# A change to a kernel

A Trainium2 kernel in raw Bass. Each change is traced through the code before it is run; then its result is given, and at the end why.

## The inputs

From the reference program:

~~~python
D_MODEL = 1024
BATCH = 1
SEQ = 256
DEPTH = 2
HEAD_DIM = 64
HEADS_PER_GROUP = 8
DILATION_GROUPS = ((128, 1), (512, 4), (2048, 16))
N_GROUPS = len(DILATION_GROUPS)
N_ATTN_HEADS = N_GROUPS * HEADS_PER_GROUP
QKV_WIDTH = N_ATTN_HEADS * HEAD_DIM
ATTN_OUT = HEADS_PER_GROUP * HEAD_DIM
CONV_WIDTH = D_MODEL
CONV_K = 3
D_FF = ((8 * D_MODEL // 3) + 127) // 128 * 128
IN_WIDTH = 3 * QKV_WIDTH + 3 * CONV_WIDTH + 2 * D_MODEL
NUM_BUCKETS = 32
MAX_DISTANCE = 2048
BLOCK = 128
N_SUB = 3
EPS = 1e-6
NEG_INF = -1e30
DEPTH_2 = 1
CHUNK = 64
N_HEADS = 16
N_KV_HEADS = 4
WINDOW = 128
WINDOW_CHUNKS = WINDOW // CHUNK
N_BUCKETS = 32
MAX_DISTANCE_2 = 128
LRU_WIDTH = D_MODEL
LRU_BLOCKS = 16
LRU_BLOCK = LRU_WIDTH // LRU_BLOCKS
CONV_WIDTH_2 = 4
LRU_C = 8.0
D_FF_2 = 2816
RMS_EPS = 1e-6
Q_W = N_HEADS * HEAD_DIM
KV_W = N_KV_HEADS * HEAD_DIM
IN_W = Q_W + 2 * KV_W + 2 * LRU_WIDTH
N_BRANCHES = 2
NEG_INF_2 = -1e30
_drawn_inputs = setup_inputs
def setup_inputs(seed=0):
    out = dict(first_inputs(seed))
    for name, value in second_inputs(seed + 1).items():
        if name != "x":
            out[name + "_2"] = value
    return out
def setup_inputs(seed=0):
    import zlib
    import numpy as np
    out = dict(_drawn_inputs(seed))
    spreads = {}
    factors = {'rg_a_b_2': 4.374, 'attn_sinks_2': 8.0, 'ffn2_post_g_2': 3.552}
    for name, (base, spread) in spreads.items():
        noise = np.random.default_rng([zlib.crc32(name.encode()), seed]).standard_normal(out[name].shape)
        drawn = base * np.exp(spread * noise) if base else spread * noise
        out[name] = __import__('jax').numpy.asarray(drawn.astype(out[name].dtype))
    for name, factor in factors.items():
        out[name] = (out[name] * factor).astype(out[name].dtype)
    return out
~~~

## The kernel

This version passes the check below. Parts that the changes do not touch are left out, as marked.

~~~python
import itertools
import math
from contextlib import ExitStack
import concourse.bass as bass
from concourse import mybir
F32 = mybir.dt.float32
F32R = mybir.dt.float32r
ALU = mybir.AluOpType
ACT = mybir.ActivationFunctionType
AX = mybir.AxisListType.X
P = 128
T = 256
D = 1024
KC = D // P
FF = 2816
UC = 256
# ... lines 17 to 19 left out
QKV = 1536
# ... lines 21 to 25 left out
BASE = [sum(UNITS[k] for k in STAGES[:s]) for s in range(len(STAGES))]
NORMS = len(STAGES)
STEPS = 16
SPREAD = ("c", "q", "g", "c", "q", "g", "c", "q", "g", "c", "ga", "g", "gc", "ga")
# ... lines 30 to 62 left out
            n = len(slot)
            if kind == "ffn" and k % 4 == 3 or kind != "ffn" and k == UNITS[kind] - 2:
                c = 3
            else:
                c = min(range(3), key=lambda q: free.get(q, -1))
            slot.append(c)
            prev.append(last.get(c, -1))
            last[c] = n
            free[c] = n + 3.5 if kind == "ffn" and k == LATE and s != 6 else n
            raws[n % 3] += 32 if is_up(s, k) else 16
            full.append(raws[n % 3])
    return slot, prev, full
SLOT, PREV, RAW_FULL = slot_tables()
def tick_of(hu):
# ... lines 77 to 82 stand in the diff
    phases = {0: (0, 8, 1, 8), 2: (3, 0, 3, 10), 3: (3, 10, 4, 8)}
    if s not in phases:
        return [None] * NG, [None] * NG
    p0, u0, p1, u1 = phases[s]
    units = [(p0, u) for u in range(u0, 12 if p1 > p0 else u1)] + [(p1, u) for u in range(u1 if p1 > p0 else 0)]
    units = iter(units)
    mid, end = [None] * NG, [None] * NG
    for i in range(1, NG):
        mid[i] = next(units)
        end[i] = next(units) if s == 0 and i in (4, 7) else None
    return mid, end
TWICE = [ada_no(*u) for u in ffn_ada(0)[1] if u]
def ada_full(n):
    return n + 2 - sum(k < n for k in TWICE)
# ... lines 97 to 128 left out
def build(nc, a, out):
    ctx = ExitStack()
    with ctx:
# ... lines 132 to 144 left out
        nl, nh = nn[:, 0, :, :], nn[:, 1, :, :]
# ... lines 146 to 149 left out
        f1 = sb("f1", [P, 512])
        f2 = sb("f2", [P, 512])
        f3 = sb("f3", [P, 512])
        cpad = sb("cpad", [P, 2, T + 4])
        oH1 = sb("oH1", [P, 4, T], F32R)
        oL1 = sb("oL1", [P, 4, T], F32R)
# ... lines 156 to 172 left out
            S = sb("S", [P, 2, 768], F32, r)
# ... lines 174 to 191 left out
        with ExitStack() as r:
            q1 = sb("q1", [P, 12, T], F32, r)
            k1 = sb("k1", [P, 12, T], F32, r)
            v1 = sb("v1", [P, 2, QKV], F32, r)
# ... lines 196 to 225 left out
        def gate_home2(kind, j):
            return f2 if kind == "gc" else f3 if j % 2 else f1
# ... lines 228 to 242 left out
        sg = f1[:, :].rearrange("p (t f) -> p t f", t=2)
        PA = ctx.enter_context(nc.psum_tensor("PA", [P, 1024], F32))
        PB = ctx.enter_context(nc.psum_tensor("PB", [P, 1024], F32))
        PC = ctx.enter_context(nc.psum_tensor("PC", [P, 2048], F32))
        prod = [PA[:, 0:512], PA[:, 512:1024], PC[:, 1536:2048]]
        both = [PA[:, :], PC[:, 0:1024], PC[:, 1024:2048]]
# ... lines 249 to 258 left out
        gate_hi = oH1[:, :, :].rearrange("p c t -> p (c t)")
        gate_lo = oL1[:, :, :].rearrange("p c t -> p (c t)")
# ... lines 261 to 271 left out
        hi_done, lo_done, unit_done = sem("hi_done"), sem("lo_done"), sem("unit_done")
# ... lines 273 to 283 left out
        v_done, qa_done, qk_done = sem("v_done"), sem("qa_done"), sem("qk_done")
# ... lines 285 to 288 left out
        cv_act, c32_done, cH_done = sem("cv_act"), sem("c32_done"), sem("cH_done")
        sg_done, m32_done = sem("sg_done"), sem("m32_done")
# ... lines 291 to 318 left out
        TAIL1 = [("ga", 0), ("ga", 1), ("ya", 0), ("gc", 0), ("yc", 0), ("gc", 1), ("yc", 1),
                 ("ga", 2), ("ga", 3), ("ya", 1), ("gc", 2), ("yc", 2), ("gc", 3), ("yc", 3)]
        TAIL2 = [(k, j) for j in range(4) for k in ("ga", "gc", "ya", "yc")]
        TAIL2 = TAIL2[:2] + TAIL2[4:5] + TAIL2[2:4] + TAIL2[5:]
        def tail_banks(tail, wide):
            n, out_ = 0, []
            for kind, j in tail:
                if kind == "ya" and wide:
                    out_.append(PC[:, 0:1024])
                else:
                    out_.append(prod[n % 3])
# ... lines 330 to 343 left out
        def d_ready(eng, s, t, h):
            if (t, h) == (1, 1):
                eng.wait_ge(unit_done, BASE[s] + UNITS[STAGES[s]])
# ... lines 347 to 350 left out
        def _(sp):
            def load(n, *srcs):
                if n >= 3:
                    sp.wait_ge(lo_done, n - 2)
                elif n == 1:
# ... lines 356 to 362 left out
            def load_ada(unit):
                if unit is None:
# ... lines 365 to 409 left out
            def mixer(s, l):
# ... lines 411 to 426 left out
                tail(s, TAIL_AT1, TAIL1,
                     {"ga": (win_v[l], 3 * QKV + 4 * D, UC), "ya": (wao_v[l], 0, 512),
                      "gc": (win_v[l], 3 * QKV + 3 * D, UC), "yc": (wco_v[l], 0, UC)}, wo_v[l], s + 1)
# ... lines 430 to 440 left out
            tail(7, TAIL_AT2 + 1, TAIL2[1:],
                 {"ga": (wgate2_v[0], D, UC), "ya": (wao2_v[0], 0, UC), "gc": (wgate2_v[0], 0, UC),
# ... lines 443 to 451 left out
        def _(gp):
# ... lines 453 to 457 left out
            gp.memset(cpad[:, :, 0:4], 0.0).then_inc(const_done, 1)
# ... lines 459 to 463 left out
            def load_gate(s):
                if s:
                    gp.wait_ge(x_done, x_ready(s - 1, 1, 1))
                if s < 6:
                    l, sub = divmod(s, 3)
# ... lines 469 to 498 left out
            for l in range(DEPTH):
                load_gate(3 * l + 1)
                for h in range(8):
                    load_bias(h, 1, (nl_done, (3 * l + 1) * 8 + 8) if h < 2 else (lg_done, l * STEPS + (2 * h - 2)))
# ... lines 503 to 515 left out
            for h in range(8):
                load_bias(h, 2, (nl_done, 7 * 8 + 8) if h < 2 else (lg_done, 2 * STEPS + 2 * h - 2))
            load_gate(8)
        @block.scalar
        def _(act):
            A = nc.scalar.activation
            def split(n):
                act.wait_ge(raw_full[n % 3], RAW_FULL[n])
                if PREV[n] >= 0:
                    act.wait_ge(unit_done, finished(PREV[n]))
                A(parts_of(n)[0], raw[:, n % 3, :], ACT.Copy).then_inc(hi_done, 1)
            def after(n):
                act.wait_ge(unit_done, finished(n))
            def ones_wide():
                A(ones_w[:, :], ident[:, :], ACT.Identity, scale=0.0, bias=1.0).then_inc(ones_rdy, 1)
            def gate_high(p):
                act.wait_ge(ada_used, ada_no(p, 11) + 1)
                A(gate_hi, acc[:, 2 * D:3 * D], ACT.Copy).then_inc(gate_h, 1)
            sums = itertools.count(1)
            def row_first(e, source, ready, k):
                E = STAT[e]
                ready(0)
                A(f2[:, :], source(0), ACT.Square, accum_out=rowsq[:, E, 0:1]).then_inc(sq_done, 1)
# ... lines 539 to 542 left out
            def row_second(e, source, ready, k):
                E = STAT[e]
                ready(1)
                A(f2[:, :], source(1), ACT.Square, accum_out=rowsq[:, E, 1:2]).then_inc(sq_done, 1)
# ... lines 547 to 563 left out
            def apply(Aq, t, between=None):
# ... lines 565 to 571 left out
                def evict(c):
                    return A(ub[:, c, :], PC[:, t * D + c * P:t * D + (c + 1) * P], ACT.Identity,
                             scale=gain[:, c:c + 1], bias=(z8 if shift is None else shift)[:, c:c + 1])
                def high(j):
                    who, count = evicted(Aq, t, j)
                    act.wait_ge(ua_done if who == "act" else ud_done, count)
                    A(nh[:, 2 * j:2 * j + 2, t * P:(t + 1) * P], ub[:, 2 * j:2 * j + 2, :], ACT.Copy)\
# ... lines 579 to 588 left out
                if between is not None:
# ... lines 590 to 597 left out
            def change(s, between, behind):
# ... lines 599 to 606 left out
                elif s == 5:
# ... lines 608 to 617 left out
                elif s == 6:
# ... lines 619 to 625 left out
                elif s == 7:
# ... lines 627 to 640 left out
            def ffn(s, fo):
                b = BASE[s]
                def silu(i, t):
                    if t:
                        after(b + up_unit(i, 1))
# ... lines 646 to 655 left out
                def hidden(i):
                    act.wait_ge(hT_done, (fo * NG + i) * 2 + 2)
                    if i > 1:
                        after(b + down_unit(i - 2))
                    A(by_tile(hid(cH, i)), turned(i), ACT.Copy).then_inc(hH_done, 2)
                def hidden_tile(i, t):
                    act.wait_ge(hT_done, (fo * NG + i) * 2 + t + 1)
                    A(by_tile(hid(cH, i))[:, t], turned(i)[:, t], ACT.Copy).then_inc(hH_done, 1)
# ... lines 664 to 688 left out
            def tick(blk, st0, s0, k, n=4):
                if 1 <= k <= n:
                    s = s0 + k - 1
                    np_, w = len(parts(blk, s)), width(s)
                    act.wait_ge(t_done, st0 + s + 1)
                    if s >= 1:
                        act.wait_ge(av_done, st0 + s)
                    A(pT[:, 0:np_ * w], PT[:, 0:np_ * w], ACT.Copy).then_inc(pt_done, 1)
                if k < n:
                    s = s0 + k
                    np_, w = len(parts(blk, s)), width(s)
                    act.wait_ge(lg_done, st0 + s + 1)
                    if blk == 1:
                        A(S[:, s % 2, 0:np_ * w], S[:, s % 2, 0:np_ * w], ACT.Exp,
                          bias=negm[:, s % 4, 0:1], accum_out=ssum[:, s % 4, 0:1]).then_inc(ex_done, 1)
                    else:
                        for e in range(2):
                            i = A(logits2(s)[:, e, :], logits2(s)[:, e, :], ACT.Exp,
                                  bias=negm[:, s % 4, e:e + 1], accum_out=ssum[:, s % 4, e:e + 1])
                        i.then_inc(ex_done, 1)
            def chunk_T(n, c, oH):
                act.wait_ge(ot_done, n + 1)
                A(oH[:, c, :], OT, ACT.Copy).then_inc(oh_done, 1)
            def tail(s, at, units, banks, to_gate, gbias, mH, m32, n0, per_chunk):
                b = BASE[s] + at
                for n, (kind, j) in enumerate(units):
# ... lines 715 to 719 left out
                    after(b + n)
                    if kind == "yc" and not last:
                        split(b + n + 3)
                    if kind in ("ga", "gc"):
                        dst = to_gate(kind, j)
                        if gbias is None:
                            A(dst[:, :], banks[n], ACT.Sigmoid).then_inc(sg_done, 1)
                        else:
                            for m in range(2):
                                c = gbias + (KC if kind == "ga" else 0) + 2 * j + m
                                i = A(dst[:, m * T:(m + 1) * T], banks[n][:, m * T:(m + 1) * T],
                                      ACT.Sigmoid, bias=vec[:, c:c + 1])
                            i.then_inc(sg_done, 1)
                    elif kind == "yc":
                        act.wait_ge(m32_done, n0 + j + 1)
                        A(mH[:, 2 * j:2 * j + 2, :].rearrange("p c t -> p (c t)"), m32[:, :], ACT.Copy)\
# ... lines 736 to 738 left out
                    elif kind != "yc":
# ... lines 740 to 787 left out
            def mixer(s, l):
                b = BASE[s]
                for n in range(6):
                    after(b + n)
                    if n % 2:
                        for t in range(2):
                            i = A(v1[:, t, n // 2 * 512:(n // 2 + 1) * 512], pair(1 - n // 2 % 2)[:, t * 512:(t + 1) * 512],
                                  ACT.Copy)
                        i.then_inc(v_done, 1)
                    split(b + n + 3)
                for n in range(12):
                    after(b + 6 + n)
                    A((k1 if n % 2 else q1)[:, n // 2 * 2:n // 2 * 2 + 2, :],
                      both[n % 3].rearrange("p (c e t) -> p c e t", c=2, e=2)[:, :, 1, :], ACT.Copy).then_inc(qa_done, 1)
                    split(b + 9 + n)
                    if n == 2:
                        gate_high(s)
                st0 = l * STEPS
                def conv_high(j):
                    act.wait_ge(c32_done, l * 4 + j + 1)
# ... lines 808 to 834 stand in the diff
                act.wait_ge(ol_done, 4 * l + 4)
                ones_wide()
            def ffn_between(s):
                def between():
                    split(BASE[s + 1] + 1)
                return between
            def wo_between(s):
                def between():
                    split(BASE[s + 1])
                    split(BASE[s + 1] + 1)
                return between
            def nothing():
                pass
            for l in range(DEPTH):
# ... lines 849 to 859 left out
            after(b + 1)
            A(k2[:, :, :].rearrange("p c t -> p (c t)"), prod[1], ACT.Copy).then_inc(kq_done, 1)
            split(b + 4)
            def queries(j, o):
                A(q2[:, 2 * j:2 * j + 2, :].rearrange("p c t -> p (c t)"), o, ACT.Copy, scale=HD ** -0.5)\
                    .then_inc(kq_done, 1)
            after(b + 2)
            queries(0, prod[2])
            split(b + 5)
            def gate2(dst, kind, j, o):
                for m in range(2):
                    c = V_BG + (KC if kind == "ga" else 0) + 2 * j + m
                    i = A(dst[:, m * T:(m + 1) * T], o[:, m * T:(m + 1) * T], ACT.Sigmoid, bias=vec[:, c:c + 1])
                i.then_inc(sg_done, 1)
# ... lines 874 to 884 left out
            def lru(j, stage):
                if stage == 0:
                    act.wait_ge(lru_v, 6 * j + 1)
                    A(lt, lw, ACT.Tanh, scale=-1.0)
                    A(ra, lw, ACT.Exp).then_inc(lru_a, 1)
                elif stage == 1:
                    act.wait_ge(lru_v, 6 * j + 3)
                    A(lt, lw, ACT.Sqrt).then_inc(lru_a, 1)
                else:
                    act.wait_ge(lru_v, 6 * j + 5)
                    A(cH[:, 2 * j:2 * j + 2, :].rearrange("p c t -> p (c t)"), lw, ACT.Copy).then_inc(cH_done, 1)
# ... lines 896 to 898 left out
            for hu in range(2 * len(SPREAD)):
                t, c, u = tick_of(hu), chunk_of(hu), hu // 2 - 1
                j, i = divmod(hu - 2, 6)
                if i == 4 and 0 <= j < 4:
                    after(b + 3 + u)
                    if j:
                        act.wait_ge(lru_v, 6 * j - 1)
                    A(gl, prod[(1, 0, 1, 0)[j]], ACT.Copy).then_inc(gc_done, 1)
                if t is not None:
                    tick(2, 32, 0, t, STEPS)
                if c is not None:
                    chunk_T(8 + c, c, oH2)
                if i == 5 and 0 <= j < 4:
                    gelu(j)
                if i == 3 and j >= 0:
# ... lines 914 to 920 stand in the diff
                if hu % 2 == 0 and u >= 0:
# ... lines 922 to 930 stand in the diff
                after(b + 16)
                gate2(f3, "ga", 1, prod[2])
                split(b + 19)
            tail(7, TAIL_AT2 + 3, TAIL2[3:], BANK2[3:], gate_home2, V_BG, mH2, m322, 8, last_chunks)
            change(7, wo_between(7), mixer_behind(8))
            ffn(8, 5)
            change(8, nothing, nothing)
        @block.vector
        def _(dve):
            V = nc.vector
            def split(n):
                dve.wait_ge(hi_done, n + 1)
                h, l = parts_of(n)
                V.tensor_tensor(l, raw[:, n % 3, :], h.bitcast(F32), ALU.subtract).then_inc(lo_done, 1)
            def low_part(n, half):
                h, l = parts_of(n)
                c = slice(half * 1024, (half + 1) * 1024)
                dve.wait_ge(hi_done, n + 1)
                i = V.tensor_tensor(l[:, c], raw[:, n % 3, c], h[:, c].bitcast(F32), ALU.subtract)
                if half:
# ... lines 951 to 953 left out
            def after(n):
                dve.wait_ge(unit_done, finished(n))
# ... lines 956 to 965 left out
            def ada(unit):
                if unit is None:
# ... lines 968 to 975 left out
            def mods(p):
                l, s = divmod(p, 3)
# ... lines 978 to 998 left out
            def normed(Aq, t):
# ... lines 1000 to 1003 left out
                elif Aq == 1:
# ... lines 1005 to 1008 left out
            def apply(Aq, t):
# ... lines 1010 to 1012 left out
                for c in range(4, KC):
                    src = PC[:, t * D + c * P:t * D + (c + 1) * P]
                    if shift is None:
# ... lines 1016 to 1023 left out
            def lows(Aq, t, pairs):
                ub = norm_tiles(Aq)[1]
                for j in pairs:
                    dve.wait_ge(nh_done, Aq * 8 + t * 4 + j + 1)
                    V.tensor_tensor(nl[:, 2 * j:2 * j + 2, t * P:(t + 1) * P], ub[:, 2 * j:2 * j + 2, :],
                                    nh[:, 2 * j:2 * j + 2, t * P:(t + 1) * P].bitcast(F32), ALU.subtract)\
                        .then_inc(nl_done, 1)
            def add_gated(s, t, halves=(0, 1)):
                for h in halves:
# ... lines 1033 to 1035 left out
                    V.tensor_tensor(f1[:, :], PC[:, t * D + h * 512:t * D + (h + 1) * 512],
                                    gate_b[:, h * 512:(h + 1) * 512], ALU.mult)
                    dve.drain()
                    V.scalar_tensor_tensor(xh, f1[:, :], 1.0 if STAGES[s] == "mix1" else 0.5, xh,
# ... lines 1040 to 1048 left out
            def post_gained(s, t):
                if t == 0:
                    dve.wait_ge(gb_full, (s + 1) * 16)
                for h, f in enumerate((f1, f3)):
# ... lines 1053 to 1055 left out
            def post_added(s, t, between=None):
                rs = recip(("p", s, t))
                for h, f in enumerate((f1, f3)):
                    xh = x[:, t, h * 512:(h + 1) * 512]
                    V.scalar_tensor_tensor(xh, f[:, :], rs, xh, ALU.mult, ALU.add).then_inc(x_done, 1)
                    if h == 0 and between is not None:
# ... lines 1062 to 1066 left out
            def change(s, early, midway, between, behind):
                Aq = s + 1
                if s < 5:
                    add_gated(s, 0)
                    midway()
                    normed(Aq, 0)
                    between()
                    mods(Aq)
                    lows(Aq, 0, (0,))
                    add_gated(s, 1, (0,))
                    lows(Aq, 0, (1,))
                    add_gated(s, 1, (1,))
                    lows(Aq, 0, (2, 3))
                    normed(Aq, 1)
                    apply(Aq, 1)
# ... lines 1082 to 1089 stand in the diff
                    add_gated(s, 1, (1,))
                    lows(Aq, 0, (2,))
                    low_part(BASE[s + 1] + 1, 0)
                    lows(Aq, 0, (3,))
                    low_part(BASE[s + 1] + 1, 1)
                    final_norm(1)
                    apply(Aq, 1)
                    behind()
                    split(BASE[s + 1] + 3)
                    recip(("n", Aq, 0))
                    recip(("n", Aq, 1))
                elif s == 6:
                    early()
                    add_postnorm(s, 0)
# ... lines 1104 to 1110 left out
                elif s == 7:
# ... lines 1112 to 1127 left out
            def ffn(s, fo, first=None):
# ... lines 1129 to 1152 left out
                if first is not None:
                    first()
                for i in range(1, NG - 1):
                    if i > 1 or first is None:
# ... lines 1157 to 1162 left out
                    if i == 1 and first is not None:
# ... lines 1164 to 1182 left out
            def tick(blk, st0, s0, k, buse, n=4):
                if k < n:
# ... lines 1185 to 1187 left out
                    dve.wait_ge(sc_done, st0 + s + 1)
                    if s % 2 == 0 and blk == 1:
                        dve.wait_ge(b_full[h % 2], (buse + h // 2 + 1) * 16)
                    elif s % 2 == 0:
                        dve.wait_ge(b_rdy, 3 * h + 3)
                    if s >= 2:
                        dve.wait_ge(t_done, st0 + s - 1)
# ... lines 1195 to 1208 left out
                if 2 <= k:
                    s = s0 + k - 2
                    dve.wait_ge(av_done, st0 + s + 1)
                    if s >= 1:
                        dve.wait_ge(o_done, st0 + s)
# ... lines 1214 to 1229 left out
            def chunk_T(n, c, oH, oL):
                dve.wait_ge(oh_done, n + 1)
                V.tensor_tensor(oL[:, c, :], OT, oH[:, c, :].bitcast(F32), ALU.subtract)\
                    .then_inc(ol_done, 1)
            def tail(s, at, units, banks, to_gate, mH, mL, m32, ya, wide, n0, sg0, per_chunk, ada_):
                sgn = sg0
                b = BASE[s] + at
                for n, (kind, j) in enumerate(units):
                    if ada_ is not None and n in TAIL_ADA:
# ... lines 1239 to 1241 left out
                    after(b + n)
                    if kind in ("ga", "gc"):
                        sgn = sgn + 1
                    elif kind == "ya":
                        dve.wait_ge(sg_done, sgn)
                        if wide:
                            for e in range(2):
                                V.tensor_tensor(ya[:, e * 512:(e + 1) * 512], banks[n][:, e * 512:(e + 1) * 512],
                                                to_gate("ga", e)[:, :], ALU.mult)
                        else:
                            V.tensor_tensor(ya[:, :], banks[n], to_gate("ga", j)[:, :], ALU.mult)
                    else:
                        dve.wait_ge(sg_done, sgn)
                        V.tensor_tensor(m32[:, :], banks[n], to_gate("gc", j)[:, :], ALU.mult)
# ... lines 1256 to 1310 left out
            def mixer(s, l):
                b = BASE[s]
                V.tensor_copy(cwl[:, :], vec[:, l * 24 + V_CONV:l * 24 + V_CONV + 24])
                for n in range(18):
                    if n == 12:
                        gates_in(s)
                    if n >= 6:
                        dve.wait_ge(qa_done, l * 12 + n - 5)
                        o = (k1 if n % 2 else q1)[:, (n - 6) // 2 * 2:(n - 6) // 2 * 2 + 2, :]
                        V.tensor_tensor(o, both[n % 3].rearrange("p (c e t) -> p c e t", c=2, e=2)[:, :, 0, :], o,
                                        ALU.add).then_inc(qk_done, 1)
# ... lines 1322 to 1326 left out
                st0 = l * STEPS
                def conv(j, taps):
                    for tap in taps:
                        if tap == 0:
                            for m in range(2):
                                V.tensor_scalar(f3[:, m * T:(m + 1) * T], cpad[:, m, 2:2 + T],
                                                cwl[:, 2 * j + m:2 * j + m + 1], None, ALU.mult)
                            continue
                        dve.drain()
                        for m in range(2):
                            V.scalar_tensor_tensor(f3[:, m * T:(m + 1) * T], cpad[:, m, 2 + tap:2 + tap + T],
                                                   cwl[:, tap * 8 + 2 * j + m:tap * 8 + 2 * j + m + 1],
                                                   f3[:, m * T:(m + 1) * T], ALU.mult, ALU.add)
                    if taps[-1] == 2:
                        dve.drain()
                        V.tensor_tensor(f3[:, :], f3[:, :], f1[:, :], ALU.mult).then_inc(c32_done, 1)
                def conv_low(j):
                    dve.wait_ge(cH_done, l * 4 + j + 1)
                    V.tensor_tensor(cL[:, 2 * j:2 * j + 2, :].rearrange("p c t -> p (c t)"), f3[:, :],
# ... lines 1346 to 1376 stand in the diff
            def nothing():
                pass
            def ffn_change(s, late, behind):
                def both():
                    split(BASE[s + 1])
                    split(BASE[s + 1] + 1)
                def early():
                    split(BASE[s + 1] + 1)
                    late()
                if s < 6:
                    change(s, nothing, late, both, behind)
                elif s == 6:
                    change(s, early, nothing, nothing, behind)
                else:
# ... lines 1391 to 1404 left out
            after(b)
            V.tensor_copy(v2[:, :, :], prod[0].rearrange("p (t f) -> p t f", t=2))
# ... lines 1407 to 1413 left out
            def lru(j, stage):
                if stage == 0:
                    dve.wait_ge(lru_a, 3 * j + 1)
                    for m in range(2):
                        i = V.tensor_scalar(lw[:, m * T:(m + 1) * T], ra[:, m * T:(m + 1) * T],
                                            lamk[:, 0, 2 * j + m:2 * j + m + 1], None, ALU.mult)
                    i.then_inc(lru_v, 1)
                    V.tensor_tensor(ig, ig, xc, ALU.mult).then_inc(lru_v, 1)
                elif stage == 1:
                    dve.wait_ge(lru_a, 3 * j + 2)
                    V.tensor_tensor(lw, ra, ra, ALU.mult)
                    dve.drain()
                    V.scalar_tensor_tensor(lw, lw, 1.0, lt, ALU.add, ALU.mult).then_inc(lru_v, 1)
                elif stage == 2:
                    dve.wait_ge(lru_a, 3 * j + 3)
                    V.tensor_tensor(lt, lt, ig, ALU.mult).then_inc(lru_v, 1)
                    dve.drain()
                    for m in range(2):
                        V.tensor_tensor_scan(lw[:, m * T:(m + 1) * T], ra[:, m * T:(m + 1) * T],
                                             lt[:, m * T:(m + 1) * T], 0.0, ALU.mult, ALU.add)
                    dve.drain()
                    dve.wait_ge(gl_done, j + 1)
                    V.tensor_tensor(lw, lw, gl, ALU.mult).then_inc(lru_v, 1)
                else:
                    dve.wait_ge(cH_done, 8 + j + 1)
                    V.tensor_tensor(cL[:, 2 * j:2 * j + 2, :].rearrange("p c t -> p (c t)"), lw,
                                    cH[:, 2 * j:2 * j + 2, :].rearrange("p c t -> p (c t)").bitcast(F32),
                                    ALU.subtract).then_inc(lru_v, 1)
            def conv2(j, c):
                after(b + 3 + 3 * j)
                V.tensor_copy(cpad[:, :, 4:], prod[1 - j % 2].rearrange("p (c t) -> p c t", c=2)).then_inc(cp_done, 1)
                if c is not None:
                    chunk_T(8 + c, c, oH2, oL2)
                dve.drain()
                for m in range(2):
                    c = 2 * j + m
                    V.tensor_scalar(xc[:, m * T:(m + 1) * T], cpad[:, m, 1:1 + T],
# ... lines 1451 to 1453 left out
            def taps2(j, taps):
                for tap in taps:
                    dve.drain()
                    for m in range(2):
                        c = V_CONV2 + 8 * tap + 2 * j + m
                        i = V.scalar_tensor_tensor(xc[:, m * T:(m + 1) * T], cpad[:, m, 1 + tap:1 + tap + T],
# ... lines 1460 to 1462 left out
            for hu in range(2 * len(SPREAD)):
                t, c, u = tick_of(hu), chunk_of(hu), (hu - 3) // 2
                j, i = divmod(hu - 2, 6)
                if t is not None:
                    tick(2, 32, 0, t, 8, STEPS)
# ... lines 1468 to 1471 left out
                if i == 4 and 1 <= j < 4:
                    lru(j - 1, 3)
                    dve.drain()
                if i == 4 and 0 <= j < 4:
                    lru(j, 0)
                if i == 5 and 0 <= j < 4:
                    lru(j, 1)
                if i == 2 and 1 <= j < 4 or i == 1 and j == 4:
                    lru(j - 1, 2)
                if i == 0 and j == 4 and c is not None:
                    chunk_T(8 + c, c, oH2, oL2)
                if hu % 2 == 1 and u >= 0:
                    split(b + 6 + u)
# ... lines 1485 to 1492 stand in the diff
            ffn_change(8, ffn(8, 5), nothing)
        @block.tensor
        def _(pe):
            MM = nc.tensor.matmul
            def arrive(n):
                pe.wait_ge(lo_done, n + 1)
            def mm3(o, n, c0, w, xh, xl, first, last):
                wh, wl = parts_of(n)
                MM(o, wh[:, c0:c0 + w], xl, start=first, stop=False, skip_group_check=True)
                MM(o, wl[:, c0:c0 + w], xh, start=False, stop=False, skip_group_check=True)
                return MM(o, wh[:, c0:c0 + w], xh, start=False, stop=last, skip_group_check=True)
            def tok3(o, n, c0, w, xh, xl, first, last):
                wh, wl = parts_of(n)
# ... lines 1506 to 1512 left out
            def half(n, o, m, xh, xl, nk=KC, cw=UC):
                for kk in range(nk):
                    i = mm3(o[:, m * T:(m + 1) * T], n, kk * cw + m * P, P, xh[:, kk, :], xl[:, kk, :],
                            kk == 0, kk == nk - 1)
                return i
            def unit(n, o, xh, xl, nk=KC, cw=UC):
                arrive(n)
                for m in range(cw // P):
                    i = half(n, o, m, xh, xl, nk, cw)
                i.then_inc(unit_done, 1)
            def unit_both(n, o):
                arrive(n)
                wh, wl = parts_of(n)
                for m in range(2):
                    for kk in range(KC):
# ... lines 1528 to 1530 left out
                        i = MM(o[:, m * 512:m * 512 + T], wl[:, c], nh[:, kk, :], start=False, stop=kk == KC - 1,
                               skip_group_check=True)
                i.then_inc(unit_done, 1)
            def wide(n, o, kh, t, first, last, Aq=None, mid=None):
# ... lines 1535 to 1537 left out
                else:
                    arrive(n)
                for e in range(2):
                    if halves and e:
                        arrive(n)
                    for kk in (0, 1) if e == 0 else (2, 3):
                        k = 4 * kh + kk
                        if Aq is not None:
                            need(Aq, t, k)
                        i = tok3(o, n, kk * 512, 512, tile_of(nh, k, t), tile_of(nl, k, t),
                                 first and kk == 0, last and kk == 3)
                    if e == 0 and mid is not None:
# ... lines 1550 to 1577 left out
            def ffn(s, fo, first=None):
                b = BASE[s]
                def up(i, kh, t, Aq=None, mid=None):
                    n = b + up_unit(i, kh)
                    m = wide(n, pair(i)[:, t * 512:(t + 1) * 512], kh, t, kh == 0, kh == 1, Aq, mid)
                    if t:
                        m.then_inc(unit_done, 1)
                    elif kh:
# ... lines 1586 to 1591 left out
                def down(i, t, h):
                    n = b + down_unit(i)
                    arrive(n)
# ... lines 1595 to 1598 left out
                    if (t, h) == (1, 1):
                        m.then_inc(unit_done, 1)
                    elif i == NG - 1:
# ... lines 1602 to 1606 left out
                if first is not None:
                    first()
                for i in range(1, NG):
# ... lines 1610 to 1617 left out
                    if i < NG - 1:
# ... lines 1619 to 1621 left out
                        if i == 1 and first is not None:
# ... lines 1623 to 1643 left out
            def tick(blk, st0, s0, k, v, taken=None, n=4):
                if k < n:
                    s = s0 + k
                    w = width(s)
                    if s >= 1:
                        pe.wait_ge(lg_done, st0 + s)
                    for g, (qt, qc, p0, kt, kc, _) in enumerate(parts(blk, s)):
                        c0 = g * w if blk == 1 else g * 512 + 256 - w
                        i = MM(SC[:, c0:c0 + w], qt[p0:p0 + HD, qc, (s % 2) * P:(s % 2 + 1) * P],
                               kt[p0:p0 + HD, kc, 0:w], start=True, stop=True, skip_group_check=True)
                    i.then_inc(sc_done, 1)
                if 1 <= k <= n:
                    s = s0 + k - 1
                    pe.wait_ge(ex_done, st0 + s + 1)
                    if s >= 1:
                        pe.wait_ge(pt_done, st0 + s)
                    nb = width(s) // P
                    for b in range(len(parts(blk, s)) * nb):
                        c0 = b * P if blk == 1 else b // nb * (width(s) + 1) + b % nb * P
                        i = nc.tensor.transpose(PT[:, b * P:(b + 1) * P], S[:, s % 2, c0:c0 + P], ident[:, :])
                    i.then_inc(t_done, 1)
                if 2 <= k:
                    s = s0 + k - 2
                    pe.wait_ge(pt_done, st0 + s + 1)
                    if s >= 1:
                        pe.wait_ge(o_done, st0 + s)
                    if taken is not None:
                        pe.wait_ge(ol_done, taken)
                    nb = width(s) // P
                    ps = parts(blk, s)
                    for g in range(len(ps)):
                        for kb in range(nb):
                            lone = blk == 2
                            c0 = (s % 2) * P + (g * HD if lone else 0)
                            i = MM(OB[:, c0:c0 + HD], pT[:, (g * nb + kb) * P:(g * nb + kb + 1) * P],
                                   v[:, kb, ps[g][5]:ps[g][5] + HD],
                                   start=(kb == 0 and (lone or g == 0)),
                                   stop=(kb == nb - 1 and (lone or g == len(ps) - 1)), skip_group_check=True)
                    i.then_inc(av_done, 1)
            def chunk_T(n, ring, o_need):
                pe.wait_ge(o_done, o_need)
                if n is not None:
                    pe.wait_ge(ol_done, n)
                for t in range(2):
                    i = nc.tensor.transpose(OT[:, t * P:(t + 1) * P], otok[:, ring, t, :], ident[:, :])
                i.then_inc(ot_done, 1)
            def tail(s, at, units, banks, oH, oL, wide_, first_unit, nka, taken, first_yc=None):
                for n, (kind, j) in enumerate(units):
# ... lines 1692 to 1694 left out
                    elif kind in ("ga", "gc"):
                        unit(k, banks[n], nh, nl)
                    elif kind == "ya":
                        pe.wait_ge(ol_done, taken)
                        unit(k, banks[n], oH, oL, nk=nka, cw=512 if wide_ else UC)
                    elif j == 0 and first_yc is not None:
# ... lines 1701 to 1703 left out
            def out_proj(s, mH, mL, n0):
                b = BASE[s] + UNITS[STAGES[s]] - 4
                def part(j, t):
                    arrive(b + j)
# ... lines 1708 to 1715 left out
                    if t:
                        m.then_inc(unit_done, 1)
# ... lines 1718 to 1766 left out
            def mixer(s, l):
                b = BASE[s]
                def value(n, t, Aq=None, mid=None):
                    m = wide(b + n, pair(1 - n // 2 % 2)[:, t * 512:(t + 1) * 512], n % 2, t, n % 2 == 0, n % 2 == 1,
                             Aq, mid)
                    if t:
                        m.then_inc(unit_done, 1)
                value(0, 0, s)
                value(1, 0, s, lambda: turn_x(s, 1))
                value(0, 1, s)
                value(1, 1, s)
                for n in range(2, 6):
                    if n == 4:
                        pe.wait_ge(v_done, l * 3 + 1)
                    value(n, 0)
                    value(n, 1)
                for n in range(12):
                    if n == 0:
                        pe.wait_ge(v_done, l * 3 + 2)
                    unit_both(b + 6 + n, both[n % 3])
                    if n == 5:
                        pe.wait_ge(v_done, l * 3 + 3)
# ... lines 1789 to 1809 stand in the diff
                ffn(3 * l, 2 * l, None if l else bias_lines)
                mixer(3 * l + 1, l)
                ffn(3 * l + 2, 2 * l + 1)
            ffn(6, 4)
            b = BASE[7]
            def values2(t, Aq):
                arrive(b)
                for k in range(KC):
                    need(Aq, t, k)
                    m = tok3(prod[0][:, t * UC:(t + 1) * UC], b, k * UC, UC, tile_of(nh, k, t), tile_of(nl, k, t),
                             k == 0, k == KC - 1)
                return m
            values2(0, 7)
            turn_x(7, 1)
            values2(1, 7).then_inc(unit_done, 1)
            unit(b + 1, prod[1], nh, nl)
            unit(b + 2, prod[2], nh, nl)
            def bank_free(u):
                if u == 0:
                    pe.wait_ge(kq_done, 1)
                elif u == 13:
                    pe.wait_ge(lru_a, 3 * 3 + 1)
                elif SPREAD[u - 2] == "c":
                    pe.wait_ge(cp_done, (u - 2) // 3 + 1)
                elif SPREAD[u - 2] == "q":
                    pe.wait_ge(kq_done, (u - 2) // 3 + 3)
                elif SPREAD[u - 2] == "g":
                    pe.wait_ge(gc_done, (u - 2) // 3 + 1)
                else:
                    pe.wait_ge(sg_done, 17)
            for hu in range(2 * len(SPREAD)):
                u, m = divmod(hu, 2)
                t, c, k, o = tick_of(hu), chunk_of(hu), b + 3 + u, prod[(u + 1) % 2 if u < 13 else 2]
                if m == 0:
                    arrive(k)
                    if u != 1:
                        bank_free(u)
                for kk in range(KC):
                    if kk == KC // 2 and c is not None:
                        chunk_T(8 + c if c else None, c % 2, 32 + 2 * c + 2)
                    i = mm3(o[:, m * T:(m + 1) * T], k, kk * UC + m * P, P, nh[:, kk, :], nl[:, kk, :],
                            kk == 0, kk == KC - 1)
                if m == 1:
                    i.then_inc(unit_done, 1)
                if t is not None:
                    if t == 0:
                        pe.wait_ge(ks_done, 1)
                    if t < STEPS and t % 4 == 0:
                        pe.wait_ge(kq_done, 2 + t // 4)
                    tick(2, 32, 0, t, v2, 8 + t // 2 - 1 if t % 2 == 0 and t >= 4 else None, STEPS)
                for j in range(4):
                    if hu == CONV_AT[j] + 2:
                        if j == 0:
                            pe.wait_ge(wrg_full, 4 * 16)
                        pe.wait_ge(xc_done, j + 1)
                        for e in range(2):
                            MM(RA[:, e * T:(e + 1) * T], wrg[:, 0, 2 * j + e, :], xc[:, e * T:(e + 1) * T],
                               start=True, stop=True, skip_group_check=True)
                            g = MM(RX[:, e * T:(e + 1) * T], wrg[:, 1, 2 * j + e, :], xc[:, e * T:(e + 1) * T],
                                   start=True, stop=True, skip_group_check=True)
# ... lines 1870 to 1875 stand in the diff
                for m in range(2):
                    for kk in range(KC):
                        if m == 0 and kk == 6:
                            pe.wait_ge(lru_v, 6 * 4)
                        i = mm3(o[:, m * T:(m + 1) * T], k, kk * UC + m * P, P, cH[:, kk, :], cL[:, kk, :],
                                kk == 0, kk == KC - 1)
                i.then_inc(unit_done, 1)
            tail(7, TAIL_AT2 + 3, TAIL2[3:], BANK2[3:], oH2, oL2, False, first_unit, KC, 16, first_recurrent)
            out_proj(7, mH2, mL2, 8)
            ffn(8, 5)
def _bias_tables(np):
    def bucket1(dist):
        d = np.maximum(dist, 1).astype(np.float32)
# ... lines 1889 to 1919 left out
~~~

## The check

Each version is built for the chip and then run in the instruction-level simulator with its race detector on. The run must end, and the outputs must be finite and agree with the reference within bounds. A version can fail by a data race, a semaphore race, a deadlock, NaN or inf, wrong values, a read of memory that it has not written, or a refusal by the build. The simulator fills memory that was never written with NaN and refuses most reads of bytes that still belong to an earlier tile.

## Change 1, to the kernel above

~~~diff
--- before.py
+++ after.py
@@ -77,6 +77,10 @@
     return None if hu % 3 == 2 or hu > 25 else hu - (hu + 1) // 3
 def chunk_of(hu):
     return hu // 3 - 1 if hu % 3 == 2 and hu >= 5 else None
+TICK_AT1 = 3
+def chunk_at(hu):
+    c, r = divmod(hu - TICK_AT1 - 6, 4)
+    return c if r == 0 and 0 <= c < 4 else None
 def ada_no(p, u):
     return u - 8 if p == 0 else 4 + (p - 1) * ADA_UNITS + u
 def ffn_ada(s):
@@ -808,27 +812,26 @@
                     A(cH[:, 2 * j:2 * j + 2, :].rearrange("p c t -> p (c t)"), f3[:, :], ACT.Copy)\
                         .then_inc(cH_done, 1)
                 def last_chunk():
-                    chunk_T(l * 4 + 3, 3, oH1)
                     conv_high(3)
-                for j in range(4):
-                    c = b + 18 + 3 * j
-                    if j:
-                        chunk_T(l * 4 + j - 1, j - 1, oH1)
-                    tick(1, st0, 4 * j, 0)
-                    tick(1, st0, 4 * j, 1)
-                    if j:
-                        conv_high(j - 1)
-                    after(c)
-                    A(f1[:, :], prod[0], ACT.Copy).then_inc(cv_act, 1)
-                    split(c + 3)
-                    tick(1, st0, 4 * j, 2)
-                    after(c + 1)
-                    A(f2[:, :], prod[1], ACT.Copy).then_inc(cv_act, 1)
-                    split(c + 4)
-                    tick(1, st0, 4 * j, 3)
-                    tick(1, st0, 4 * j, 4)
-                    after(c + 2)
-                    split(c + 5)
+                for hu in range(24):
+                    j, r = divmod(hu, 6)
+                    c, o = b + 18 + hu // 2, chunk_at(hu)
+                    if o is not None:
+                        chunk_T(l * 4 + o, o, oH1)
+                    if TICK_AT1 <= hu < TICK_AT1 + STEPS + 2:
+                        tick(1, st0, 0, hu - TICK_AT1, STEPS)
+                    if r == 1:
+                        if j:
+                            conv_high(j - 1)
+                        after(c)
+                        A(f1[:, :], prod[0], ACT.Copy).then_inc(cv_act, 1)
+                    elif r == 3:
+                        after(c)
+                        A(f2[:, :], prod[1], ACT.Copy).then_inc(cv_act, 1)
+                    elif r == 5:
+                        after(c)
+                    if r % 2:
+                        split(c + 3)
                 gates = {0: f1, 1: f2, 2: f1, 3: f2}
                 tail(s, TAIL_AT1, TAIL1, BANK1, lambda kind, j: gates[j] if kind == "ga" else f3, None,
                      mH1, m321, l * 4, last_chunk)
@@ -914,7 +917,7 @@
                     recurrent_gates(j)
                 if i == 3 and 1 <= j < 4:
                     lru(j - 1, 2)
-                if i == 0 and j >= 1:
+                if i == 0 and 1 <= j < 4:
                     lru(j - 1, 1)
                 if i == 4 and 0 <= j < 4:
                     lru(j, 0)
@@ -922,9 +925,11 @@
                     after(b + 3 + u)
                     if SPREAD[u] == "q":
                         queries(u // 3 + 1, prod[(u + 1) % 2])
-                    elif SPREAD[u] in ("ga", "gc"):
+                    split(b + 6 + u)
+                    if i == 0 and j == 4:
+                        lru(j - 1, 1)
+                    if SPREAD[u] in ("ga", "gc"):
                         gate2(f1 if SPREAD[u] == "ga" else f2, SPREAD[u], 0, prod[1])
-                    split(b + 6 + u)
                 if i == 1 and j == 4:
                     lru(j - 1, 2)
             def last_chunks():
@@ -1082,8 +1087,8 @@
                 elif s == 5:
                     add_gated(s, 0)
                     midway()
+                    split(BASE[s + 1])
                     final_norm(0)
-                    split(BASE[s + 1])
                     lows(Aq, 0, (0,))
                     add_gated(s, 1, (0,))
                     lows(Aq, 0, (1,))
@@ -1346,31 +1351,30 @@
                                     cH[:, 2 * j:2 * j + 2, :].rearrange("p c t -> p (c t)").bitcast(F32),
                                     ALU.subtract)
                 def last_chunk():
-                    chunk_T(l * 4 + 3, 3, oH1, oL1)
                     conv(3, (0, 1, 2))
                     conv_low(3)
-                for j in range(4):
-                    c = b + 18 + 3 * j
-                    if j:
-                        chunk_T(l * 4 + j - 1, j - 1, oH1, oL1)
-                    tick(1, st0, 4 * j, 0, l * 4)
-                    if j:
+                for hu in range(24):
+                    j, r = divmod(hu, 6)
+                    c, o = b + 18 + hu // 2, chunk_at(hu)
+                    if o is not None:
+                        chunk_T(l * 4 + o, o, oH1, oL1)
+                    if TICK_AT1 <= hu < TICK_AT1 + STEPS + 2:
+                        tick(1, st0, 0, hu - TICK_AT1, l * 4, STEPS)
+                    if r == 0 and j:
                         conv(j - 1, (0, 1))
-                    tick(1, st0, 4 * j, 1, l * 4)
-                    if j:
+                    elif r == 1 and j:
                         conv(j - 1, (2,))
                         conv_low(j - 1)
-                    tick(1, st0, 4 * j, 2, l * 4)
-                    split(c + 3)
-                    tick(1, st0, 4 * j, 3, l * 4)
-                    split(c + 4)
-                    tick(1, st0, 4 * j, 4, l * 4)
-                    after(c + 2)
-                    dve.wait_ge(cv_act, (l * 4 + j + 1) * 2)
-                    V.tensor_tensor(cpad[:, :, 4:], prod[2].rearrange("p (c t) -> p c t", c=2),
-                                    f2[:, :].rearrange("p (c t) -> p c t", c=2), ALU.mult)
-                    tick(1, st0, 4 * j, 5, l * 4)
-                    split(c + 5)
+                    elif r == 2:
+                        split(c + 2)
+                    elif r == 3:
+                        split(c + 3)
+                    elif r == 5:
+                        after(c)
+                        dve.wait_ge(cv_act, (l * 4 + j + 1) * 2)
+                        V.tensor_tensor(cpad[:, :, 4:], prod[2].rearrange("p (c t) -> p c t", c=2),
+                                        f2[:, :].rearrange("p (c t) -> p c t", c=2), ALU.mult)
+                        split(c + 3)
                 gates = {0: f1, 1: f2, 2: f1, 3: f2}
                 tail(s, TAIL_AT1, TAIL1, BANK1, lambda kind, j: gates[j] if kind == "ga" else f3,
                      mH1, mL1, m321, ya1, True, l * 4, l * 8, last_chunk, s + 1)
@@ -1485,8 +1489,8 @@
                 if i == 3 and c is not None:
                     chunk_T(8 + c, c, oH2, oL2)
             def last_chunks():
+                lru(3, 3)
                 split(b + 19)
-                lru(3, 3)
             tail(7, TAIL_AT2 + 3, TAIL2[3:], BANK2[3:], gate_home2, mH2, mL2, m322, ya2, False, 8, 19, last_chunks,
                  None)
             wo_change(7, lambda: split(BASE[8] + 2))
@@ -1789,21 +1793,23 @@
                         gate_sums(s)
                 st0 = l * STEPS
                 pe.wait_ge(gate_rdy, s + 1)
-                for j in range(4):
-                    c = b + 18 + 3 * j
-                    for u in range(3):
-                        arrive(c + u)
-                        half(c + u, prod[u], 0, nh, nl)
-                        if u == 0 and j:
-                            chunk_T(l * 4 + j - 1 if j > 1 else None, (j - 1) % 2, st0 + 4 * j)
-                        if j == 0 and u == 0:
-                            pe.wait_ge(qk_done, 12 * (l + 1))
-                        tick(1, st0, 4 * j, 2 * u, v1, l * 4 + j if j else None)
-                        half(c + u, prod[u], 1, nh, nl).then_inc(unit_done, 1)
-                        tick(1, st0, 4 * j, 2 * u + 1, v1)
+                for hu in range(24):
+                    u, m = divmod(hu, 2)
+                    c, o, k = b + 18 + u, chunk_at(hu), hu - TICK_AT1
+                    if m == 0:
+                        arrive(c)
+                    i = half(c, prod[u % 3], m, nh, nl)
+                    if m:
+                        i.then_inc(unit_done, 1)
+                    if o is not None:
+                        chunk_T(l * 4 + o if o else None, o % 2, st0 + 4 * o + 4)
+                    if k == 0:
+                        pe.wait_ge(qk_done, 12 * (l + 1))
+                    if 0 <= k < STEPS + 2:
+                        tick(1, st0, 0, k, v1, l * 4 + o + 1 if o is not None else None, STEPS)
                 def first_unit(k, o):
+                    pe.wait_ge(cv_act, l * 8 + 8)
                     unit(k, o, nh, nl)
-                    chunk_T(l * 4 + 3, 1, st0 + 16)
                 tail(s, TAIL_AT1, TAIL1, BANK1, oH1, oL1, True, first_unit, 4, l * 4 + 4)
                 out_proj(s, mH1, mL1, l * 4)
             for l in range(DEPTH):
@@ -1870,6 +1876,7 @@
                         g.then_inc(rg_mm, 1)
             def first_unit(k, o):
                 pe.wait_ge(ol_done, 16)
+                pe.wait_ge(sg_done, 18)
                 unit(k, o, oH2, oL2)
             def first_recurrent(k, o):
                 arrive(k)
~~~

### Trace

1. The diff, hunk by hunk.
- Helpers: `TICK_AT1 = 3`, and `chunk_at(hu)`, which gives 0..3 at hu = 9, 13, 17, 21.
- ACT mixer: four five-tick batches become 24 half units with one 16-step pipeline. It touches `f1`, `f2`, `prod`, `OT`, `oH1`, `cv_act`, `hi_done`.
- ACT block 2: `split(b + 6 + u)` moves ahead of `gate2` (`sg_done`, `prod[1]`), and `lru(3, 1)` now follows that split.
- DVE change 5: `split(BASE[s + 1])` goes before `final_norm(0)`.
- DVE mixer: the same loop (`cpad`, `f3`, `oL1`, `lo_done`); `last_chunk` loses `chunk_T`.
- DVE `last_chunks`: `lru(3, 3)` precedes `split(b+19)`.
- PE mixer: halves, `chunk_T` and `tick` per half unit; `first_unit` gains a `cv_act` wait and loses `chunk_T`.
- PE block 2: `first_unit` gains `sg_done` 18.

2. Weight splits. ACT at hu=1, 3, 5 splits units 3, 4, 5. DVE at hu=2 runs `split(c + 2)` with c = unit 1, so unit 3; hu=3 gives unit 4 and hu=5 unit 5. At hu=19..23 the last three are 12, 13, 14, in order on both engines. No unit is skipped or doubled.

3. Bank reuse: can unit 3 write `prod[0]` while ACT still reads unit 0? ACT copies to `f1` before `split(c + 3)`, DVE's low part follows `hi_done`, and PE's `arrive` waits for `lo_done`. The same chain covers `prod[1]`. DVE reads `prod[2]` before its own split at r=5. Unit 12 is further held by `cv_act` l*8+8, and eight copies per layer give exactly that. This closes.

4. Entry into the loop. PE now writes units 0 and 1 (`prod[0]`, `prod[1]`, both in PA) before `qk_done`. PA also held `both[0]`, last used by pair n=9. Whether `lo_done` for unit b+18 follows DVE's add at loop index 15 depends on lines 1322 to 1326, which are left out; the old code also wrote `prod[0]` before this wait. Scores begin at hu=3, after `qk_done` 12*(l+1).

5. Pipeline, first trips. At hu=3, k=0: PE scores, DVE logits, ACT exp of step 0. At hu=4, PE transposes step 0 after `ex_done` 1 and ACT copies after `t_done` 1. At hu=5, PE does AV of step 0 after `pt_done` 1 and DVE outputs it. Middle trip k=6: scores 6, transpose 5, AV 4. S has two slots, guarded by `t_done` st0+s-1; `negm` and `ssum` have four, and output trails logits by two steps. Last trip k=17 at hu=20 does only AV and output of step 15. Every wait is met by an earlier or parallel item.

6. Chunk hand-over. At hu=9 PE waits `o_done` st0+4; DVE made step 3's output at hu=8 (k=5). PE transposes to OT, ACT copies, DVE subtracts and raises `ol_done`. PE's k=6 tick waits `ol_done` l*4+1 before AV 4, after issuing transpose 5, which ACT's next tick needs. No cycle. Chunk 3 at hu=21 needs `o_done` st0+16, supplied at hu=20. Ring o%2: step 8's output comes at k=10, after DVE's `chunk_T(0)`, so chunk 0 has been read.

7. `f1` and `f2`. ACT rewrites `f1` at r=1 after `conv_high(j - 1)`, which waits `c32_done`, raised by the multiply that reads `f1`. `f2` for group j+1 comes after that same wait, which lies behind the `cpad` multiply on DVE. Closed.

8. `cpad`, written by DVE and read by DVE. Is the write complete when `conv` reads it? The Trainium skill's VectorE page says the pipeline flush does not make a same-engine read-after-write safe; it reports that a semaphore or one intervening op removed the stale read on silicon. The kernel is stricter: `taps2` calls `dve.drain()` before each tap, and `conv` before taps 1 and 2, although the dependent op with the same `m` is two ops back. `conv2` also drains after its `cpad` write. `conv` itself has no drain before tap 0.
For j=0..2 the write is at r=5 and the read at r=0 of the next group, after a full tick at hu=6, 12, 18. There `dve.wait_ge(av_done, ...)` and left-out lines 1195 to 1208 and 1214 to 1229 stand between.

9. The last group. At hu=23 there is no tick, as 23 is not below 21, and no chunk. DVE writes `cpad[:, :, 4:]`, issues `split(c + 3)` (unit 14) and enters `tail`. `last_chunk` now begins with `conv(3, (0, 1, 2))`, whose first op reads `cpad[:, m, 2:2 + T]`.
In the old order tick 5 followed the write and raised `o_done`; `chunk_T` then waited `oh_done`, behind `ot_done`, behind `o_done` st0+16. That wait proved the older `cpad` write complete. Both are gone from this place. `hi_done` in `split` says nothing about `cpad`, and that split's `lo_done` is not waited on by DVE.

10. Can something in `tail` order it? `last_chunk` has to run before the tail's first `ya`, since ACT's gate for ("ga", 0) overwrites `f1`, which conv 3 reads. `after(b + 0)` is unit 12, whose PE work needs the lows of unit 12 and `cv_act` 8, neither behind the `cpad` write. Only `after` of unit 14 would be behind it, through `lo_done` of unit 14. The call site and the `ada` body are left out, so a drain there cannot be excluded. On the printed lines nothing orders the pair.

11. Block 2 on ACT. At hu=26, u=12: `after(b + 15)`, `split(b + 18)`, `lru(3, 1)`, `gate2`. Stage 1 waits `lru_v` 21, which DVE gives at hu=24. PE's unit 15 needs `sg_done` 17, from u=10. The early split could let a later unit reach `prod[1]` before `gate2`, but `first_unit` waits `sg_done` 18 (16 from the mixers plus two). Closed.

12. `last_chunks`: `lru(3, 3)` waits `cH_done` 12, which ACT raises at hu=27, before its `split(b + 19)`. No cycle. In change 5, ACT's order around its split is left out; DVE's earlier split only needs ACT's high part, and no printed line makes that wait on `final_norm`.

13. Weighing. Banks, counts and the pipeline close. The remaining fault is the `cpad` write at hu=23 against conv 3's tap 0, which lost both its semaphore chain and its tick. The race detector would most likely report it in the first mixer, ahead of any value check, unless a left-out tail line drains DVE. The forecast is a data race, with real doubt because of those unseen lines.

Verdict before the run: it fails with a data race (chance of passing: 46 in 100).

### Result

The version passed the check. It also gave the right result on a Trainium2 chip.

## Why change 1 passed

A near version failed with a data race:

~~~text
PsumBankConflict: PSUM bank conflict (core 0): PE WRITE(PA) and the earlier Activation READ(PA) both use PSUM bank 1, partitions 0-31, and nothing orders them: the earlier instruction is Activation instruction #1001 and engine PE is only synchronized with Activation instructions through #999.
Prior Instruction I-3405 : ACT Activation out=[dt.float32@f2_set+256:[[512, 128], [1, 256]]] in=[dt.float32@PA_set+768:[[1024, 128], [1, 256]], dt.float32@vec_set+369:[[384, 128], [1, 1]], 1, 0] func=ActivationFunctionType.Sigmoid  update:S[sg_done]++1
[cut]
~~~

From that version to this one:

~~~diff
--- before.py
+++ after.py
@@ -1877,4 +1877,5 @@
             def first_unit(k, o):
                 pe.wait_ge(ol_done, 16)
+                pe.wait_ge(sg_done, 18)
                 unit(k, o, oH2, oL2)
             def first_recurrent(k, o):
~~~

The riskiest edit is on ACT at `u = 12`: `split(b + 6 + u)` now precedes `gate2`. The "gc" gate reads `prod[1]`, bank 1 of `PA`. PE's likely conflicting write is `first_recurrent`, unit b+18, entered through `arrive(k)`.

Before the change, ACT made b+18's high part after `gate2`, so `hi_done`, then `lo_done`, carried the gate's reads to PE. Now that high part comes first. DVE still runs `lru(3, 2)`, which waits for ACT's Sqrt, before its `split(b + 18)`, so `arrive` covers ACT only through the Sqrt.

The message fits: ACT #1001 is the second Sigmoid half, from `PA_set+768` to `f2_set+256`, with `S[sg_done]++1`. PE is synchronized only through #999, likely that Sqrt.

`pe.wait_ge(sg_done, 18)` restores the order. Each mixer tail gives 8, so 16; "ga" at u = 10 makes 17 and "gc" makes 18. The wait stands in `first_unit`, unit b+17, ahead of b+18 on PE. ACT reaches the gate without needing b+17, so no cycle forms.

The rule comes from the message and the Trainium skill's PSUM page: engines sharing a bank and quadrant must be ordered. The near version on a chip: not run.

The trace in hindsight. Steps 8 to 10 went wrong, and step 13 took its forecast of a data race from them. They found no semaphore or drain between the write `V.tensor_tensor(cpad[:, :, 4:], ...)` and conv 3's tap 0, and step 10 left open only a drain in `ada`.

Step 8 itself reported that one intervening DVE op removed the stale read on silicon. Step 9 then listed `split(c + 3)`, whose `V.tensor_tensor(l, raw[:, n % 3, :], ...)` runs between write and read, and considered its semaphores, neither of which orders the pair. The doubt is closed by the left-out `ada` call, which `tail` makes before `last_chunk` and which runs `dve.drain()`. That this drain is what satisfied the checker is likely; no message names the `cpad` pair.

Step 11 closed the PSUM risk with the right line and count, but did not name the unit or its `arrive` chain. It also misdated `lru_v` 21: DVE's `lru(3, 1)` runs at i = 5, so hu = 25, not 24.

To carry over. When a weight split moves ahead of a PSUM read on the same engine, check whether that split's semaphore chain was what freed the bank for the later matmul. For a same-engine read after write, look for a wait or a drain, in left-out lines too, before calling it unordered.
